# A change to a kernel

A Trainium2 kernel in raw Bass. Each change is traced through the code before it is run; then its result is given, and at the end why.

## The inputs

From the reference program:

~~~python
D_MODEL = 1024
BATCH = 1
SEQ = 256
DEPTH = 1
N_HEADS = 8
HEAD_DIM = 128
ATTN_WIDTH = N_HEADS * HEAD_DIM
ROPE_THETA = 10000.0
IDX_HEADS = 8
IDX_DIM = 64
IDX_TOPK_MAX = 256
Q_BLOCK = 32
SGU_GROUPS = 8
SGU_WIDTH = 1024
SGU_GROUP_DIM = SGU_WIDTH // SGU_GROUPS
CHUNK = 128
N_GROUPS = 4
EXPERTS_PER_GROUP = 8
N_EXPERTS = N_GROUPS * EXPERTS_PER_GROUP
TOP_K_INNER = 2
D_EXPERT = 256
NORM_EPS = 1e-6
SPLIT_SIZES = (ATTN_WIDTH, ATTN_WIDTH, ATTN_WIDTH,
               IDX_HEADS * IDX_DIM, IDX_DIM, IDX_HEADS,
               SGU_WIDTH, SGU_WIDTH,
               D_MODEL, D_MODEL)
D_IN_PROJ = sum(SPLIT_SIZES)
HEAD_DIM_2 = 64
A_HEADS = 4
B_HEADS = 4
C_HEADS = 8
C_KV_HEADS = 2
A_W = A_HEADS * HEAD_DIM_2
B_W = B_HEADS * HEAD_DIM_2
C_QW = C_HEADS * HEAD_DIM_2
C_KVW = C_KV_HEADS * HEAD_DIM_2
N_BRANCH = 3
IN_SIZES = (A_W, A_W, A_W, B_W, B_W, B_W, B_HEADS, C_QW, C_KVW, C_KVW, D_MODEL, D_MODEL, D_MODEL)
IN_COLS = sum(IN_SIZES)
MOBA_BLOCK = 256
def setup_inputs(seed=0):
    out = dict(first_inputs(seed))
    for name, value in second_inputs(seed + 1).items():
        if name != "x":
            out[name + "_2"] = value
    return out
def setup_inputs(seed=0):
    import zlib
    import numpy as np
    out = dict(_drawn_inputs(seed))
    spreads = {}
    factors = {'sgu_norm_g': 2.796,
     'b_router_group': 4.862,
     'b_router_expert': 3.831,
     'ln1_2': 2.712,
     'sinks_2': 5.041,
     'conv_b_2': 3.824,
     'ln2_2': 3.273}
    for name, (base, spread) in spreads.items():
        noise = np.random.default_rng([zlib.crc32(name.encode()), seed]).standard_normal(out[name].shape)
        drawn = base * np.exp(spread * noise) if base else spread * noise
        out[name] = __import__('jax').numpy.asarray(drawn.astype(out[name].dtype))
    for name, factor in factors.items():
        out[name] = (out[name] * factor).astype(out[name].dtype)
    return out
~~~

## The kernel

This version passes the check below. Parts that the changes do not touch are left out, as marked.

~~~python
import numpy as np
import concourse.bass as bass
from concourse import mybir
from contextlib import ExitStack
P = 128
S = 256
NT = S // P
D = 1024
KT = D // P
HEADS = 8
IDX_HEADS = 8
IDX_DIM = 64
# ... lines 13 to 15 left out
EXPERTS = 32
FE = 256
BANK = 512
UNIT = 512
STAGES = 2
QUAD = 4
TOPK_ROUNDS = SELECT // 8
POOL_SPLITS = (("pc", 0), ("wo2", 0))
CAP = P // QUAD
QUADS = EXPERTS // QUAD
# ... lines 26 to 140 left out
    for half in range(2):
        steps.append({"op": "split", "unit": units_one, "half": half})
    for half in range(2):
# ... lines 144 to 208 left out
        after = next(n for n, s in enumerate(steps) if (s.get("kind"), s.get("i")) == behind)
# ... lines 210 to 232 left out
def two_blocks(nc, a, out):
# ... lines 234 to 239 left out
    with ctx:
        def sb(name, shape, dt=fp32):
            return ctx.enter_context(nc.sbuf_tensor(name, shape, dt))
        def sem(name):
            return ctx.enter_context(nc.semaphore(name))
# ... lines 245 to 249 left out
        def at_kib(name, kib, shape, dt=fp32):
            return nc.alloc_sbuf_tensor_at(name, shape, dt, offset=base + int(kib * KIB))
# ... lines 252 to 260 left out
        h_tok = at_kib("h_tok", 96, [P, NT, D])
        x_hi = at_kib("x_hi", 104, [P, KT, S], r32)
        x_lo = at_kib("x_lo", 112, [P, KT, S], r32)
        qk = at_kib("qk", 120, [P, 2 * KT * S])
# ... lines 265 to 269 left out
        v_tok = at_kib("v_tok", 136, [P, NT, D])
# ... lines 271 to 273 left out
        sv = at_kib("sv", 152, [P, NT * D])
        sv_tok = sv[:, :].rearrange("p (t d) -> p t d", t=NT)
        gate_sv = sv[:, :].rearrange("p (f t) -> p f t", t=S)
        down_hi = at_kib("down_hi", 152, [P, 2 * D], r32)
        gate_ga = at_kib("gate_ga", 160, [P, KT, S])
        sgu_bias = gate_ga[:, 4:8, :].rearrange("p f t -> p (f t)")
        down_lo = at_kib("down_lo", 160, [P, 2 * D], r32)
        down_hi9 = at_kib("down_hi9", 32, [P, 2 * D], r32)
# ... lines 282 to 290 stand in the diff
        rope_a = mreg[:, 0:2 * BANK].rearrange("p (b n) -> p b n", b=2)
        rope_b = mreg[:, 2 * BANK:4 * BANK].rearrange("p (b n) -> p b n", b=2)
# ... lines 293 to 297 left out
        sgu_raw = oreg[:, 0:D].rearrange("p (g s) -> p g s", g=8)
        sgu_wt = oreg[:, D:2 * D].rearrange("p (g t) -> p g t", g=8)
# ... lines 300 to 336 left out
        ss, ms, rstd, nwt, half_neg, ss_g, rstd2, scale_q = [cell(NT) for _ in range(8)]
# ... lines 338 to 343 left out
        rows_a, rows_b = qk[:, 0:P], qk[0:88, P:2 * P]
        rel_lhs, bucket = qk[0:34, 2 * P:2 * P + 12], qk[0:34, 512:512 + SKEW]
        rel_row = qk[0:12, 1024:1024 + SKEW]
        raw_group = qk[:, 1536:1568].rearrange("p (k n) -> p k n", n=GROUPS)
        raw_expert = qk[:, 1568:1824].rearrange("p (k n) -> p k n", n=EXPERTS)
# ... lines 349 to 353 left out
        chosen, inside, left, weight, rank, gate = [choice[:, 1, 64 * n:64 * n + 64].rearrange("p (t e) -> p t e", t=NT) for n in range(6)]
        gmax, best, neg_g, neg_v, gsum, den, most = [choice[:, 0, 320 + 2 * n:322 + 2 * n] for n in range(7)]
# ... lines 356 to 361 stand in the diff
        act_feat = qk[:, 2304:2560].rearrange("p (f c) -> p f c", f=2)
        y_slots = qk[:, 2560:3584]
        x_feat = [qk[:, c:c + D].rearrange("p (k t) -> p k t", k=KT) for c in (2560, 768)]
        square_junk = qk[:, 1792:2304]
        conv = qk[:, 0:2048].rearrange("p (b m t) -> p b m t", b=2, m=4)
        silu_ff = qk[:, 2048:3072].rearrange("p (b n) -> p b n", b=2)
        ps = ctx.enter_context(nc.psum_tensor("ps", [P, 8, BANK], fp32))
        bias_rows = nc.dram_tensor("bias_rows", [12, COPIES, SKEW], fp32).ap()
        loaded = [sem(f"loaded{n}") for n in range(STAGES)]
        first_in, scat0, rstd2_ready = sem("first_in"), sem("scat0"), sem("rstd2_ready")
        xn_ready, xn_hi = sem("xn_ready"), sem("xn_hi")
# ... lines 373 to 379 stand in the diff
        gain2_in, turns_ready = sem("gain2_in"), sem("turns_ready")
        gain_in, vec_in, tab_in, misc_in, pos_in = sem("gain_in"), sem("vec_in"), sem("tab_in"), sem("misc_in"), sem("pos_in")
        x_in = [sem(f"x_in{n}") for n in range(NT)]
        bias_out, bias_in, normf_in, lnf_in, out_done = sem("bias_out"), sem("bias_in"), sem("normf_in"), sem("lnf_in"), sem("out_done")
# ... lines 384 to 386 left out
        dve_done, act_done, pool_done = sem("dve_done"), sem("act_done"), sem("pool_done")
# ... lines 388 to 400 left out
        gated, pab_added, merged_ready, h_ready = sem("gated"), sem("pab_added"), sem("merged_ready"), sem("h_ready")
        sel_ready, npass_ready = sem("sel_ready"), sem("npass_ready")
# ... lines 403 to 409 stand in the diff
        down_a, down_b, y_a, y_b, scattered = sem("down_a"), sem("down_b"), sem("y_a"), sem("y_b"), sem("scattered")
        scaled, squares_g, ms_ready, rstd_ready = sem("scaled"), sem("squares_g"), sem("ms_ready"), sem("rstd_ready")
# ... lines 412 to 423 left out
            def step(self, ins):
                self.n += 1
                ins.then_inc(self.done, 1)
                self.eng.wait_ge(self.done, self.n)
# ... lines 428 to 442 left out
        def wait_split(eng, n, half=1):
# ... lines 444 to 490 left out
        def interleaved(x, t, s):
            return x[:, t, :].rearrange("p (s q k) -> p s k q", s=2, k=4)[:, s, :, :]
        def by_tile(x, t, s):
            return x[:, t, :].rearrange("p (s k q) -> p s k q", s=2, k=4)[:, s, :, :]
        moe_up = [moe_ring[:, n, :].rearrange("p (e k c) -> p e k c", e=QUAD, k=4) for n in range(2)]
        moe_down = moe_ring[:, 2, :].rearrange("p (e f c) -> p e f c", e=QUAD, f=2)
        up_last = [x[:, n, :, :].rearrange("p f c -> p (f c)").rearrange("p (k c) -> p k c", c=UNIT)
# ... lines 498 to 503 stand in the diff
                return up_odd[:, j, :, :] if j < 2 else (up_odd_c, up_odd_d)[j - 2][:, :, :]
            return moe_up[half][:, j, :, :]
        def expert_down(p, j, last=False):
# ... lines 507 to 515 left out
        def _(eng):
# ... lines 517 to 523 left out
            def load(n):
# ... lines 525 to 528 left out
                elif name in first:
                    c = first[name] + i * UNIT
                    eng.dma_start(staged3(n), w_in[:, :, c:c + UNIT]).then_inc(full, 16)
                elif name in ("wa", "wb", "wo", "wo2"):
                    w = {"wa": wa, "wb": wb, "wo": wo, "wo2": wo2}[name]
                    eng.dma_start(staged3(n), w[:, :, i * UNIT:(i + 1) * UNIT]).then_inc(full, 16)
# ... lines 535 to 543 left out
                elif name in ("qka", "kbvb"):
                    c = {"qka": 0, "kbvb": 1024}[name]
                    eng.dma_start(staged3(n), w_in2[:, :, c:c + UNIT]).then_inc(full, 16)
# ... lines 547 to 552 left out
                elif name == "g2":
                    c = GATE0 + i * UNIT
                    eng.dma_start(staged3(n), w_in2[:, :, c:c + UNIT]).then_inc(full, 16)
# ... lines 556 to 565 left out
            for t in range(NT):
                eng.dma_start(h_tok[:, t, :], x_view[:, t, :]).then_inc(x_in[t], 16)
# ... lines 568 to 574 left out
            def small_loads():
# ... lines 576 to 581 left out
                eng.dma_start(sgu_bias, a["sgu_b"][0].rearrange("g t -> (g t)").unsqueeze(0).broadcast_to([P, D])).then_inc(misc_in, 16)
# ... lines 583 to 585 left out
                eng.dma_start(b_router[:, 0:GROUPS], a["b_router_group"].broadcast_to([P, GROUPS])).then_inc(misc_in, 16)
                eng.dma_start(b_router[:, GROUPS:], a["b_router_expert"].broadcast_to([P, EXPERTS])).then_inc(misc_in, 16)
                eng.dma_start(b_f, a["b_f_2"].broadcast_to([P, HEADS_B])).then_inc(misc_in, 16)
                eng.dma_start(sinks, a["sinks_2"].broadcast_to([P, HEADS_C])).then_inc(misc_in, 16)
# ... lines 590 to 600 stand in the diff
                    src = w_down[:, e, :, :].rearrange("p e f n -> p (e f n)")
                    eng.dma_start(expert_down(p, j, last).rearrange("p f n -> p (f n)"), src).then_inc(down_last_in if last else moe_in[2 + p], 16)
            def load_rest(it0):
                def next_quad(i, p):
# ... lines 605 to 611 stand in the diff
                        next_quad(i, p)
                        load_down(i * 2 + 2 + p, p)
# ... lines 614 to 620 stand in the diff
                if n == STAGES:
                    row_loads()
# ... lines 623 to 627 left out
                if n == units_one - 2:
                    eng.wait_ge(pj_full, where["wa", 3] + 1)
                    load_up(1, 1, 0, low)
# ... lines 631 to 633 left out
            load_up(0, 0, 0, low)
            eng.wait_ge(merged_ready, 4)
            load_up(1, 1, 0, high)
            wait_split(eng, units_one - 1)
            load_up(0, 0, 0, high)
            eng.wait_ge(pj_full, units[units_one - 2]["read"])
            load_up(0, 0, 1, low)
# ... lines 641 to 643 left out
            eng.wait_ge(wo_read, 2)
            load_down(1, 1, range(3, 4))
# ... lines 646 to 651 stand in the diff
            with eng.If(passes > 1):
                with eng.Fori(1, passes) as r:
                    eng.wait_ge(up_a, r * QUADS)
                    load_up(0, 0, 0)
                    load_up(1, 1, 0)
                    eng.wait_ge(down_b, r * QUADS - 1)
# ... lines 658 to 663 stand in the diff
                if n == units_one + STAGES:
                    eng.wait_ge(down_b, passes * QUADS)
                if n == units_one + STAGES + 1:
                    eng.wait_ge(bias_out, 16)
                    for p in range(0, P, COPIES):
                        skewed = bass.AP(bias_rows.tensor, P - 1 - p, [[SKEW - 1, COPIES], [COPIES * SKEW, 12], [1, S]])
# ... lines 670 to 675 stand in the diff
                    wait_split(eng, n - STAGES)
                load(n)
# ... lines 678 to 692 left out
            eng.wait_ge(dve_split, 12)
# ... lines 694 to 698 left out
            eng.dma_start(wide_g2, a["ln_f_2"].unsqueeze(0).broadcast_to([P, D])).then_inc(lnf_in, 16)
# ... lines 700 to 707 left out
        def _(eng):
            mm = eng.matmul
# ... lines 710 to 730 left out
            def fill_pj(s):
# ... lines 732 to 738 left out
                if kind in ("wo", "wo2") and i == 0:
                    for k in range(0, KT, 2):
                        coming.append((k, lambda k=k: eng.wait_ge(dve_split, (4 if kind == "wo" else 8) + k // 2 + 1)))
# ... lines 742 to 757 left out
                elif kind == "wa":
                    if i == 0:
                        eng.wait_ge(dve_split, 4)
# ... lines 761 to 908 left out
            def router_logits(bank, t):
                for k in range(KT):
                    last = mm(ps[:, bank, 0:GROUPS + EXPERTS], x_feat[t][:, k, :], w_router[:, k, :], start=(k == 0), stop=(k == KT - 1))
                return last
            def route():
                at = where["lg", 0]
                def residual(t, hf):
                    b = 2 * t + hf
                    eng.wait_ge(at_free[b], (at - b) // 4 + 1)
                    eng.wait_ge(h_ready, 3 + t)
                    mm(ps[:, 4 + b, :], ident[:, :], h_tok[:, t, hf * BANK:(hf + 1) * BANK], start=True, stop=False,
# ... lines 920 to 928 stand in the diff
                eng.wait_ge(sel_ready, 1)
                eng.wait_ge(h_ready, 4)
                mm(ps[:, 2, 0:32], tri[:, 0:P], chosen[:, 0, :], start=True, stop=True).then_inc(rank_full, 1)
                for k in range(4):
                    last = eng.transpose(ps[:, 0, k * P:(k + 1) * P], interleaved(h_tok, 1, 1)[:, k, :], ident[:, :])
                last.then_inc(xt_full, 1)
                residual(0, 1)
                wait_read(eng, "at", "xt", 1)
# ... lines 937 to 943 stand in the diff
                mm(ps[:, 2, 32:64], tri[:, P:S], chosen[:, 0, :], start=True, stop=False)
                mm(ps[:, 2, 32:64], tri[:, 0:P], chosen[:, 1, :], start=False, stop=True)
                mm(ps[:, 2, 64:96], tri[:, P:S], chosen[:, 0, :], start=True, stop=False)
# ... lines 947 to 953 stand in the diff
            def residual_into_psum(t):
# ... lines 955 to 958 left out
                for hf in range(2):
                    mm(ps[:, 4 + 2 * t + hf, :], ident[:, :], h_tok[:, t, hf * BANK:(hf + 1) * BANK],
# ... lines 961 to 983 left out
            def gather(it, freed):
                eng.wait_ge(pick_ready, it + 1)
                eng.wait_ge(y_a, freed)
# ... lines 987 to 996 stand in the diff
                eng.wait_ge(act_ready, it + 1)
                for half in range(2):
                    if half == 1:
                        if not final:
                            gather(it + 1, it + 1)
                        eng.wait_ge(gate_pick_ready, it + 1)
                        eng.wait_ge(actf_ready, it + 1)
# ... lines 1004 to 1007 left out
                    eng.wait_ge((xg_a, xg_b)[half], it + 1)
# ... lines 1009 to 1017 stand in the diff
                            last = mm(ps[CAP * j:CAP * (j + 1), 2, :], xg[p][:, k, CAP * j:CAP * (j + 1)],
                                      expert_up(p, half, j, final)[:, kk, :], start=(k == 0), stop=(k == KT - 1),
                                      skip_group_check=True)
                    last.then_inc((up_a, up_full)[half], 1)
                eng.wait_ge(act_ready, it + 2)
# ... lines 1023 to 1025 left out
                eng.wait_ge(actf_ready, it + 2)
                if not final:
                    eng.wait_ge(xg_b, it + 2)
                if final:
                    eng.wait_ge(down_last_in, r * 64 + 64)
                elif p == 0:
                    eng.wait_ge(moe_in[2], it * 32 + 64)
                else:
                    eng.wait_ge(moe_in[3], r * (32 * (QUADS - 2)) + q * 32 + 32)
# ... lines 1035 to 1041 left out
                eng.wait_ge(spread_ready, it + 1)
                for t in range(NT):
                    for half in range(2):
                        if t == 0:
                            eng.wait_ge((y_a, y_b)[half], it + 2)
# ... lines 1047 to 1122 left out
        def _(eng):
            act = eng.activation
            chain = Chain(eng, act_done)
            eng.dma_start(pos_i, a["positions"][0:1, :].broadcast_to([P, S])).then_inc(pos_in, 16)
            eng.dma_start(freq, a["c_freq"]).then_inc(pos_in, 16)
            def squares_of(i, t):
# ... lines 1129 to 1132 left out
                act(xs_tok[:, t, :], h_tok[:, t, :], ACT.Square, accum_out=ss[:, t:t + 1]).then_inc(squares, 1)
            def between(t):
# ... lines 1135 to 1138 left out
                act(junk[:, t, :], h_tok[:, t, :], ACT.Square, accum_out=ss_g[:, t:t + 1]).then_inc(squares_g, 1)
            def norm(i):
# ... lines 1141 to 1148 left out
                for b in range(4):
                    eng.wait_ge(norm_tr, 4 * (0, None, 1, 2)[i] + b + 1)
                    for m in range(2):
                        k = 2 * b + m
                        act((raw_hi if i == 2 else x_hi)[:, k, :], ps[:, norm_bank(i, b), m * S:(m + 1) * S], ACT.Copy,
                            scale=vec[:, g0 + k:g0 + k + 1]).then_inc(xf_act, 1)
            def split(n, half):
# ... lines 1156 to 1161 left out
                act(split_pair(n)[0][:, cols], staged(n)[:, cols], ACT.Copy).then_inc(hi_ready, 1)
            def split_tiles(hi, src, f):
                act(hi[:, f:f + 2, :], src[:, f:f + 2, :], ACT.Copy).then_inc(act_split, 1)
            def evac_pj(s):
# ... lines 1166 to 1171 left out
                if kind == "v":
                    act(v_tok[:, i % 2, (i // 2) * BANK:(i // 2 + 1) * BANK], src, ACT.Copy).then_inc(free, 1)
# ... lines 1174 to 1177 left out
                elif kind == "ga":
                    if i == 2:
                        eng.wait_ge(mixed, 4)
                    act(gate_ga[:, 2 * i:2 * i + 2, :], two, ACT.Tanh, scale=0.5).then_inc(free, 1)
                elif kind == "gb":
                    if i == 0:
                        eng.wait_ge(at_full, where["mix", 3] + 1)
                    act(gate_sv[:, 2 * i:2 * i + 2, :], two, ACT.Tanh, scale=0.5).then_inc(free, 1)
                elif kind == "g2":
                    dst = (su, gate_sv, gate_ga)[i // 4]
                    j = i % 4
                    act(dst[:, 2 * j:2 * j + 2, :], two, ACT.Tanh, scale=0.5).then_inc(free, 1)
# ... lines 1190 to 1195 left out
                elif kind == "qka" and i == 0:
                    act(qk2_feat[:, 0:2, :], two, ACT.Copy).then_inc(free, 1)
                elif kind == "kbvb":
                    if i == 1:
                        act(v_tok[:, :, 384:640], two, ACT.Copy).then_inc(free, 1)
                    else:
                        act(qk2_feat[:, 6:8, :], two, ACT.Copy).then_inc(free, 1)
                elif kind == "qbkc":
                    f, tiles = ((4, 2), (12, 1))[i]
                    act(qk2_feat[:, f:f + tiles, :], two[:, 0:tiles, :], ACT.Copy).then_inc(free, 1)
                elif kind == "qc":
                    act(qk2_feat[:, 8 + 2 * i:10 + 2 * i, :], two, ACT.Copy).then_inc(free, 1)
            def evac_at(s):
# ... lines 1209 to 1211 left out
                if kind == "xt":
                    half_square(i % 2, i // 2)
                    eng.wait_ge(at_full, n + 1)
                    act(x_feat[i % 2][:, 4 * (i // 2):4 * (i // 2) + 4, :], src.rearrange("p (k t) -> p k t", k=4), ACT.Copy).then_inc(free, 1)
# ... lines 1216 to 1220 left out
                elif kind == "xn":
                    eng.wait_ge(at_full, n + 1)
                    for m in range(2):
                        k = 2 * i + m
                        act(x_hi[:, k, :], src[:, m * S:(m + 1) * S], ACT.Copy, scale=vec[:, C_LN1 + k:C_LN1 + k + 1]).then_inc(xn_hi, 1)
                elif kind == "rrow":
                    eng.wait_ge(at_full, n + 1)
                    act(r_row[:, :], src[:, 0:S], ACT.Copy).then_inc(free, 1)
                elif kind == "sguw":
                    eng.wait_ge(at_full, n + 1)
                    act(sgu_wt[:, 4 * i:4 * i + 4, :], src.rearrange("p (g t) -> p g t", g=4), ACT.Copy).then_inc(free, 1)
# ... lines 1232 to 1241 left out
                elif kind == "pt":
# ... lines 1243 to 1245 left out
                    act(ptb[:, i % 2, :], src[:, 0:384], ACT.Copy).then_inc(free, 1)
                elif kind == "av":
                    eng.wait_ge(at_full, n + 1)
                    if i < HEADS:
                        act(ya_hi[:, i, :], src[:, 0:S], ACT.Copy).then_inc(av_hi, 1)
                    else:
                        act(o2_hi[:, out2(i - HEADS)[1], :], src[:, 0:S], ACT.Copy).then_inc(av_hi, 1)
# ... lines 1253 to 1260 left out
            def half_square(t, s):
                eng.wait_ge(h_ready, 2 * s + t + 1)
                if (t, s) != (0, 0):
                    eng.wait_ge(half_squares, 2 * s + t)
                act(square_junk, h_tok[:, t, s * BANK:(s + 1) * BANK], ACT.Square, scale=D ** -0.5,
# ... lines 1266 to 1284 stand in the diff
                        it = r * QUADS + q
                        eng.wait_ge(spread_full, it + 2)
                        eng.wait_ge(scattered, it + 1)
                        act(spread, ps[:, 3, 0:S], ACT.Copy).then_inc(spread_ready, 1)
                        eng.wait_ge(up_full, it + 1)
                        act(silu_g, ps[:, 2, 0:S], ACT.Silu).then_inc(silu_ready, 1)
                        eng.wait_ge(act_tr, it + 1)
                        act(act_feat, ps[:, 3, S:2 * S].rearrange("p (f c) -> p f c", f=2), ACT.Copy).then_inc(actf_ready, 1)
                        eng.wait_ge(down_a, it + 1)
                        act(y_slots[:, 0:BANK], ps[:, 0, :], ACT.Copy).then_inc(y_a, 1)
# ... lines 1295 to 1300 left out
            def log_sigmoid():
                eng.wait_ge(exp_f, 1)
                act(lf2, logf, ACT.Exp, scale=-1.0).then_inc(exp_f, 1)
                eng.wait_ge(exp_f, 3)
                act(lf2, lf2, ACT.Ln).then_inc(ln_f, 1)
            def ff_split_up(u, p):
# ... lines 1307 to 1311 left out
                for half in range(2):
                    cols = slice(half * KT * UNIT // 2, (half + 1) * KT * UNIT // 2)
                    act(ff_pair(1 - p)[0][:, cols], ff_stage(p)[:, cols], ACT.Copy).then_inc(ff_hi, 1)
            def ffn():
                def split_down(u, p):
# ... lines 1317 to 1321 left out
                    act(ff_down_pair(u)[0], ff_down_stage(p), ACT.Copy).then_inc(ffd_hi, 1)
                def unit(u, p):
# ... lines 1324 to 1338 left out
                    act(act_hi[:, p, :, :].rearrange("p m t -> p (m t)"), silu_ff[:, p, :], ACT.Copy).then_inc(ff_act_hi, 1)
# ... lines 1340 to 1354 left out
            for s in steps:
# ... lines 1356 to 1387 left out
                elif s["op"] == "last":
                    eng.wait_ge(rstd_ready, 2)
                    eng.wait_ge(scaled, 5)
                    act(y_tok[:, 1, BANK:D], h_tok[:, 1, BANK:D], ACT.Copy, scale=rstd[:, 1:2]).then_inc(y_ready[1], 1)
# ... lines 1392 to 1394 left out
        def _(eng):
            tt, ts, stt = eng.tensor_tensor, eng.tensor_scalar, eng.scalar_tensor_tensor
# ... lines 1397 to 1403 left out
            def norm_tile(i, t):
# ... lines 1405 to 1407 left out
                ts(xs_tok[:, t, :], h_tok[:, t, :], rstd[:, one], None, ALU.mult).then_inc(xs_ready, 1)
# ... lines 1409 to 1423 left out
            def split(n, half):
# ... lines 1425 to 1428 left out
                tt(lo[:, cols], staged(n)[:, cols], hi[:, cols].bitcast(fp32), ALU.subtract).then_inc(lo_ready, 1)
            splits = [0]
            def split_tiles(lo, src, hi, f):
                splits[0] += 1
                eng.wait_ge(act_split, splits[0])
                tt(lo[:, f:f + 2, :], src[:, f:f + 2, :], hi[:, f:f + 2, :].bitcast(fp32), ALU.subtract).then_inc(dve_split, 1)
            def ff_split_up(u, p, halves=range(2)):
                for half in halves:
# ... lines 1437 to 1439 left out
                    tt(lo[:, cols], ff_stage(p)[:, cols], hi[:, cols].bitcast(fp32), ALU.subtract).then_inc(ff_lo, 1)
# ... lines 1441 to 1489 left out
            def evac_pj(s):
# ... lines 1491 to 1540 left out
                elif kind == "qka" and i == 1:
                    eng.wait_ge(pj_full, n + 1)
                    tt(qk2_feat[:, 2:4, :], two, r_row[:, :].unsqueeze(1).broadcast_to([P, 2, S]), ALU.mult).then_inc(free, 1)
# ... lines 1544 to 1547 left out
                    step(ts(lf2, lf2, 1.0, None, ALU.add))
# ... lines 1549 to 1552 left out
            def router_weights():
                eng.wait_ge(router_in, 32)
                eng.wait_ge(gain2_in, 32)
                gain = gain2.unsqueeze(2)
                tt(w_router[:, :, 0:GROUPS], raw_group, gain.broadcast_to([P, KT, GROUPS]), ALU.mult)
                tt(w_router[:, :, GROUPS:], raw_expert, gain.broadcast_to([P, KT, EXPERTS]), ALU.mult).then_inc(router_ready, 1)
            def first_rstd(t):
# ... lines 1560 to 1566 stand in the diff
                inner = lambda x: x.rearrange("p (g e) -> p g e", g=GROUPS)
                step(stt(lg[:, t, :], src[:, 0:GROUPS + EXPERTS], rstd[:, one], b_router, ALU.mult, ALU.add))
# ... lines 1569 to 1571 left out
                step(stt(g_cell[0][:, t, :], g, gmax[:, one], falling[:, 0:GROUPS], ALU.is_equal, ALU.mult))
                step(eng.tensor_reduce(best[:, one], g_cell[0][:, t, :], X, ALU.max))
                step(ts(g_cell[2][:, t, :], g_cell[0][:, t, :], best[:, one], 2e30, ALU.is_equal, ALU.mult))
                step(stt(inner(inside[:, t, :]), g_cell[2][:, t, :].unsqueeze(2).broadcast_to([P, GROUPS, PER_GROUP]), 1e30, inner(e),
                         ALU.subtract, ALU.min))
                step(eng.max(top8[:, t, :], inside[:, t, :]))
                pair = top2[:, 8 * t:8 * t + 8]
                step(eng.tensor_copy(pair[:, 0:2], top8[:, t, 0:2]))
# ... lines 1580 to 1590 stand in the diff
                eng.wait_ge(spread_full, it + 1)
                for t in range(NT):
                    of = gate[:, t, experts].unsqueeze(2).broadcast_to([P, QUAD, CAP])
                    last = tt(pick_gate[:, t, :, :], pick[:, t, :, :], of, ALU.mult)
                last.then_inc(gate_pick_ready, 1)
            def copy_gathered(it, p):
                for half in range(2):
                    eng.wait_ge((gather_a, gather_b)[half], it + 1)
                    g2 = gain2[:, 4 * half:4 * half + 4].unsqueeze(2).broadcast_to([P, 4, P])
                    tt(xg[p][:, 4 * half:4 * half + 4, :], ps[:, half, :].rearrange("p (k c) -> p k c", k=4), g2,
                       ALU.mult).then_inc((xg_a, xg_b)[half], 1)
# ... lines 1602 to 1608 stand in the diff
                eng.wait_ge(lg_full, 1)
# ... lines 1610 to 1616 stand in the diff
                eng.sem_inc(gates_in, 1)
                copy_gathered(0, 0)
                flat = lambda x: x.rearrange("p t e -> p (t e)")
                eng.wait_ge(gates_exp, 4)
                step(tt(flat(gate), flat(chosen), flat(weight), ALU.mult))
                step(eng.tensor_reduce(den, gate, X, ALU.add))
                step(tt(den, den, gsum, ALU.mult))
                step(eng.reciprocal(den, den))
                for t in range(NT):
                    last = ts(gate[:, t, :], gate[:, t, :], den[:, t:t + 1], None, ALU.mult)
# ... lines 1627 to 1631 left out
            def evac_at(s):
# ... lines 1633 to 1651 left out
                elif kind == "av":
# ... lines 1653 to 1659 left out
                    tt(lo, src[:, 0:S], hi.bitcast(fp32), ALU.subtract).then_inc(free, 1)
# ... lines 1661 to 1687 left out
                elif kind == "qk":
# ... lines 1689 to 1697 left out
                    else:
# ... lines 1699 to 1705 left out
                        else:
                            of = [scale_q[:, t:t + 1] if kind2 == "a" else SCALE2 for t in range(NT)]
# ... lines 1708 to 1759 left out
            def sgunorm():
# ... lines 1761 to 1772 left out
                step(ts(ms, mv[:, :, 1], EPS, None, ALU.add))
                eng.sem_inc(sgu_var, 1)
                eng.wait_ge(sgu_pow, 1)
                newton(rstd, ms, nwt)
                for t in range(NT):
                    ts(sv_tok[:, t, :], sv_tok[:, t, :], mv[:, t, 0:1], rstd[:, t:t + 1], ALU.subtract, ALU.mult).then_inc(sgu_normed, 1)
            def moe():
# ... lines 1780 to 1786 stand in the diff
                def products(it):
                    eng.wait_ge(silu_ready, it + 1)
                    tt(act_tok, silu_g, ps[:, 2, S:2 * S], ALU.mult).then_inc(act_ready, 1)
                    eng.wait_ge(down_b, it + 1)
                    eng.tensor_copy(y_slots[:, BANK:2 * BANK], ps[:, 1, :]).then_inc(y_b, 1)
                def quads(it0):
                    with eng.Fori(0, QUADS // 2 - 1) as i:
# ... lines 1794 to 1796 left out
                    gathered(it0 + QUADS - 1, QUADS - 1, 1)
# ... lines 1798 to 1801 left out
                with eng.If(passes > 1):
                    with eng.Fori(1, passes) as r:
                        flat = rank.rearrange("p t e -> p (t e)")
                        ts(flat, flat, float(CAP), None, ALU.subtract).then_inc(pos_updated, 1)
# ... lines 1806 to 1808 left out
                eng.wait_ge(normf_in, 16)
                eng.wait_ge(scat0, passes * QUADS)
                tt(h_tok[:, 0, :], ps[:, 4:6, :].rearrange("p b n -> p (b n)"), wide_g[:, :], ALU.mult).then_inc(scaled, 1)
                eng.wait_ge(scattered, passes * QUADS + 1)
                eng.wait_ge(scaled, 1)
                for hf in range(2):
                    half = slice(hf * BANK, (hf + 1) * BANK)
                    tt(h_tok[:, 1, half], ps[:, 6 + hf, :], wide_g[:, half], ALU.mult).then_inc(scaled, 1)
            def ffn():
                def split_down(u, p):
                    eng.wait_ge(ffd_hi, u + 1)
                    hi, lo = ff_down_pair(u)
                    tt(lo, ff_down_stage(p), hi.bitcast(fp32), ALU.subtract).then_inc(ffd_lo, 1)
                def unit(u, p):
# ... lines 1823 to 1841 left out
                    tt(flat(act_lo), silu_ff[:, p, :], flat(act_hi).bitcast(fp32), ALU.subtract).then_inc(ff_act_lo, 1)
# ... lines 1843 to 1859 left out
            def between_norm():
# ... lines 1861 to 1871 left out
                for t in range(NT):
                    ts(xs_tok[:, t, :], h_tok[:, t, :], rstd2[:, t:t + 1], None, ALU.mult).then_inc(xn_ready, 1)
# ... lines 1874 to 1879 left out
            def last_norm(t):
# ... lines 1881 to 1886 left out
                ts(y_tok[:, t, 0:n], h_tok[:, t, 0:n], rstd[:, one], None, ALU.mult).then_inc(y_ready[t], 1)
# ... lines 1888 to 1922 left out
        def _(eng):
# ... lines 1924 to 1939 left out
            def power(count, tile=slice(0, NT)):
                eng.wait_ge(squares, count)
                step(eng.tensor_scalar(ms[:, tile], ss[:, tile], 1.0 / D, EPS, ALU.mult, ALU.add))
                eng.tensor_tensor(rstd[:, tile], ms[:, tile], half_neg[:, tile], ALU.pow).then_inc(pow_ready, 1)
# ... lines 1944 to 1954 left out
            for s in steps:
# ... lines 1956 to 1980 left out
                elif s["op"] == "route" or (kind, i) == ("xt", 2):
                    t = 1 if s["op"] == "route" else 0
                    one = slice(t, t + 1)
                    eng.wait_ge(half_squares, 3 + t)
                    step(eng.tensor_tensor(ms[:, one], ss_half[:, 2 * t:2 * t + 1], ss_half[:, 2 * t + 1:2 * t + 2], ALU.add))
                    step(eng.tensor_scalar(ms[:, one], ms[:, one], EPS, None, ALU.add))
                    eng.tensor_tensor(rstd[:, one], ms[:, one], half_neg[:, one], ALU.pow).then_inc(router_pow, 1)
# ... lines 1988 to 2000 left out
                elif kind == "relbias":
                    eng.wait_ge(relrow_ready, 1)
                    eng.dma_start(bias_rows, rel_row.unsqueeze(1).broadcast_to([12, COPIES, SKEW])).then_inc(bias_out, 16)
# ... lines 2004 to 2013 left out
                elif s["op"] == "sgunorm":
                    eng.wait_ge(sgu_var, 1)
                    eng.tensor_tensor(rstd, ms, half_neg, ALU.pow).then_inc(sgu_pow, 1)
# ... lines 2017 to 2039 left out
~~~

## The check

Each version is built for the chip and then run in the instruction-level simulator with its race detector on. The run must end, and the outputs must be finite and agree with the reference within bounds. A version can fail by a data race, a semaphore race, a deadlock, NaN or inf, wrong values, a read of memory that it has not written, or a refusal by the build. The simulator fills memory that was never written with NaN and refuses most reads of bytes that still belong to an earlier tile.

## Change 1, to the kernel above

~~~diff
--- before.py
+++ after.py
@@ -282,9 +282,10 @@
         down_lo9 = at_kib("down_lo9", 40, [P, 2 * D], r32)
         y_tok = at_kib("y_tok", 104, [P, NT, D])
         y_junk = at_kib("y_junk", 112, [P, NT, D])
-        wide_g = at_kib("wide_g", 100, [P, D])
+        wide_g = at_kib("wide_g", 176, [P, D])
         choice = at_kib("choice", 192, [P, NT, D])
         mreg = at_kib("mreg", 168, [P, NT * D])
+        up_extra = at_kib("up_extra", 168, [P, KT // 2, UNIT])
         xs_tok = mreg[:, :].rearrange("p (t d) -> p t d", t=NT)
         junk = mreg[:, :].rearrange("p (t d) -> p t d", t=NT)
         merged = mreg[:, :].rearrange("p (f t) -> p f t", t=S)
@@ -356,6 +357,7 @@
         far = 4096.0
         pick = qk[:, 0:256].rearrange("p (t e c) -> p t e c", t=NT, e=QUAD)
         pick_gate = qk[:, 256:512].rearrange("p (t e c) -> p t e c", t=NT, e=QUAD)
+        pick_x = qk[:, 3584:3840].rearrange("p (t e c) -> p t e c", t=NT, e=QUAD)
         spread = qk[:, 512:768]
         xg = [qk[:, 768:1792].rearrange("p (k c) -> p k c", k=KT), at_kib("xg_odd", 198, [P, KT, P])]
         silu_g, act_tok = qk[:, 1792:2048], qk[:, 2048:2304]
@@ -373,7 +375,7 @@
         hi_ready, lo_ready, pool_lo_ready = sem("hi_ready"), sem("lo_ready"), sem("pool_lo_ready")
         act_split, dve_split = sem("act_split"), sem("dve_split")
         router_in, router_ready, rows_ready = sem("router_in"), sem("router_ready"), sem("rows_ready")
-        half_squares, router_pow, router_rstd, routed_xs = sem("half_squares"), sem("router_pow"), sem("router_rstd"), sem("routed_xs")
+        half_squares, router_pow = sem("half_squares"), sem("router_pow")
         xt_full, xt_copied, lg_full, rank_full = sem("xt_full"), sem("xt_copied"), sem("lg_full"), sem("rank_full")
         wo_read = sem("wo_read")
         first_picked, residual_in, gates_in, gates_exp = sem("first_picked"), sem("residual_in"), sem("gates_in"), sem("gates_exp")
@@ -403,7 +405,8 @@
         pos_updated = sem("pos_updated")
         moe_in = [sem(f"moe_in{n}") for n in range(5)]
         up_last_in, down_last_in = sem("up_last_in"), sem("down_last_in")
-        pick_ready, gate_pick_ready = sem("pick_ready"), sem("gate_pick_ready")
+        turn_in = [sem("turn_in0"), sem("turn_in1")]
+        pick_made, pick_ready, gate_pick_ready = sem("pick_made"), sem("pick_ready"), sem("gate_pick_ready")
         gather_a, gather_b, spread_full, spread_ready = sem("gather_a"), sem("gather_b"), sem("spread_full"), sem("spread_ready")
         xg_a, xg_b, up_a, up_full = sem("xg_a"), sem("xg_b"), sem("up_a"), sem("up_full")
         silu_ready, act_ready, act_tr, actf_ready = sem("silu_ready"), sem("act_ready"), sem("act_tr"), sem("actf_ready")
@@ -498,6 +501,8 @@
                    for x in (down_odd_a, down_odd_b) for n in range(2)]
         down_last = [moe_up[1][:, j, :, :].rearrange("p k c -> p (k c)").rearrange("p (f c) -> p f c", c=D) for j in range(QUAD)]
         def expert_up(p, half, j, last=False):
+            if (p, half, j) == (1, 1, 0):
+                return up_extra[:, :, :]
             if last and half == 1:
                 return up_last[j]
             if (p, half) == (1, 0):
@@ -590,11 +595,18 @@
             w_up = a["w_expert_in"][0].rearrange("e (s p k) n -> s p e k n", s=2, p=P)
             w_down = a["w_expert_out"][0].rearrange("e (p f) n -> p e f n", p=P)
             low, high = range(0, 2), range(2, 4)
+            lead, others = range(0, 1), range(1, 4)
             def load_up(q, p, half, experts=range(QUAD), last=False):
                 for j in experts:
                     e = slice(q * QUAD + j, q * QUAD + j + 1) if isinstance(q, int) else bass.ds(q * QUAD + j, 1)
                     src = w_up[half][:, e, :, :].rearrange("p e k n -> p (e k n)")
-                    eng.dma_start(expert_up(p, half, j, last).rearrange("p k n -> p (k n)"), src).then_inc(up_last_in if last else moe_in[4 if (p, half) == (1, 0) else half], 16)
+                    if half == 1 and j == 0:
+                        landed = turn_in[p]
+                    elif last:
+                        landed = up_last_in
+                    else:
+                        landed = moe_in[4 if (p, half) == (1, 0) else half]
+                    eng.dma_start(expert_up(p, half, j, last).rearrange("p k n -> p (k n)"), src).then_inc(landed, 16)
             def load_down(q, p, experts=range(QUAD), last=False):
                 for j in experts:
                     e = slice(q * QUAD + j, q * QUAD + j + 1) if isinstance(q, int) else bass.ds(q * QUAD + j, 1)
@@ -605,7 +617,8 @@
                     eng.wait_ge(up_a, i * 2 + 1 + p + it0)
                     load_up(i * 2 + 2 + p, p, 0)
                     eng.wait_ge(up_full, i * 2 + 1 + p + it0)
-                    load_up(i * 2 + 1 + p, 1 - p, 1)
+                    load_up(i * 2 + 1 + p, 1 - p, 1, others)
+                    load_up(i * 2 + 2 + p, p, 1, lead)
                     eng.wait_ge(down_b, i * 2 + 1 + p + it0)
                 with eng.Fori(0, QUADS // 2 - 2) as i:
                     for p in range(2):
@@ -614,7 +627,7 @@
                 next_quad(QUADS // 2 - 2, 0)
                 load_down(QUADS - 2, 0)
                 next_quad(QUADS // 2 - 2, 1)
-                load_up(QUADS - 1, 1, 1, last=True)
+                load_up(QUADS - 1, 1, 1, others, last=True)
                 eng.wait_ge(up_full, QUADS - 1 + it0)
                 load_down(QUADS - 1, 1, last=True)
             for n in range(units_one):
@@ -646,6 +659,8 @@
             eng.wait_ge(pj_full, units[units_one - 1]["read"])
             load_up(0, 0, 1, high)
             load_down(1, 1, range(2, 3))
+            eng.wait_ge(dve_split, 8)
+            load_up(1, 1, 1, lead)
             load_rest(0)
             eng.wait_ge(npass_ready, 1)
             passes = eng.value_load(npass_i[0:1, 0:1], min_val=1, max_val=S // CAP)
@@ -658,6 +673,7 @@
                     load_down(0, 0)
                     eng.wait_ge(down_b, r * QUADS)
                     load_up(0, 0, 1)
+                    load_up(1, 1, 1, lead)
                     load_down(1, 1)
                     load_rest(r * QUADS)
             for n in range(units_one, len(units)):
@@ -670,6 +686,7 @@
                         eng.dma_start(bias2[p:p + COPIES], skewed).then_inc(bias_in, 16)
                 if n == units_one:
                     eng.wait_ge(y_b, passes * QUADS)
+                    eng.dma_start(wide_g[:, :], a["norm_f_g"].unsqueeze(0).broadcast_to([P, D])).then_inc(normf_in, 16)
                 elif n == units_one + 1:
                     eng.wait_ge(up_a, passes * QUADS)
                 elif n > units_one + STAGES:
@@ -920,9 +937,8 @@
                        skip_group_check=True).then_inc(residual_in, 1)
                 def gather_of(half, t):
                     for kk in range(4):
-                        k = 4 * half + kk
-                        last = mm(ps[:, half, kk * P:(kk + 1) * P], xs_tok[:, t, k * P:(k + 1) * P],
-                                  pick[:, t, :, :].rearrange("p e c -> p (e c)"), start=(t == 0 and kk == 0), stop=(t == 1),
+                        last = mm(ps[:, half, kk * P:(kk + 1) * P], interleaved(h_tok, t, half)[:, kk, :],
+                                  pick_x[:, t, :, :].rearrange("p e c -> p (e c)"), start=(t == 0 and kk == 0), stop=(t == 1),
                                   skip_group_check=True)
                     return last
                 residual(0, 0)
@@ -937,7 +953,6 @@
                 eng.wait_ge(xt_copied, 1)
                 router_logits(3, 1).then_inc(lg_full, 1)
                 eng.wait_ge(first_picked, 1)
-                eng.wait_ge(routed_xs, 1)
                 for half in range(2):
                     gather_of(half, 0)
                 eng.wait_ge(sel_ready, 2)
@@ -947,7 +962,6 @@
                 mm(ps[:, 2, 64:96], tri[:, P:S], chosen[:, 1, :], start=False, stop=True).then_inc(rank_full, 1)
                 residual(1, 0)
                 eng.wait_ge(pick_ready, 1)
-                eng.wait_ge(routed_xs, 2)
                 for half in range(2):
                     gather_of(half, 1).then_inc((gather_a, gather_b)[half], 1)
                 residual(1, 1)
@@ -987,10 +1001,9 @@
                 eng.wait_ge(y_b, freed)
                 for half in range(2):
                     for kk in range(4):
-                        k = 4 * half + kk
                         for t in range(NT):
-                            last = mm(ps[:, half, kk * P:(kk + 1) * P], xs_tok[:, t, k * P:(k + 1) * P],
-                                      pick[:, t, :, :].rearrange("p e c -> p (e c)"), start=(t == 0), stop=(t == 1))
+                            last = mm(ps[:, half, kk * P:(kk + 1) * P], interleaved(h_tok, t, half)[:, kk, :],
+                                      pick_x[:, t, :, :].rearrange("p e c -> p (e c)"), start=(t == 0), stop=(t == 1))
                     last.then_inc((gather_a, gather_b)[half], 1)
             def quad(r, q, p, final=False):
                 it = r * QUADS + q
@@ -1009,9 +1022,11 @@
                     if half == 0:
                         eng.wait_ge(moe_in[(0, 4)[p]], it * 32 + (64, 32)[p])
                     elif final:
-                        eng.wait_ge(up_last_in, r * 64 + 64)
+                        eng.wait_ge(up_last_in, r * 48 + 48)
                     else:
-                        eng.wait_ge(moe_in[1], r * (64 * (QUADS - 1)) + q * 64 + 64)
+                        eng.wait_ge(moe_in[1], r * (48 * (QUADS - 1)) + q * 48 + 48)
+                    if half == 1:
+                        eng.wait_ge(turn_in[p], it * 8 + (16, 8)[p])
                     for kk in range(4):
                         k = 4 * half + kk
                         for j in range(QUAD):
@@ -1266,19 +1281,11 @@
                     accum_out=ss_half[:, 2 * t + s:2 * t + s + 1]).then_inc(half_squares, 1)
             def route():
                 half_square(1, 1)
-                for t in range(NT):
-                    eng.wait_ge(router_rstd, t + 1)
-                    for s in range(2):
-                        last = act(by_tile(xs_tok, t, s), interleaved(h_tok, t, s), ACT.Copy, scale=rstd[:, t:t + 1])
-                    last.then_inc(routed_xs, 1)
                 eng.wait_ge(gates_in, 1)
                 for t in range(NT):
                     act(weight[:, t, :], inside[:, t, :], ACT.Exp, bias=neg_v[:, t:t + 1]).then_inc(gates_exp, 1)
                     act(g_cell[1][:, t, :], lg[:, t, 0:GROUPS], ACT.Exp, bias=neg_g[:, t:t + 1],
                         accum_out=gsum[:, t:t + 1]).then_inc(gates_exp, 1)
-                eng.wait_ge(residual_in, 4)
-                eng.wait_ge(routed_xs, NT)
-                eng.dma_start(wide_g[:, :], a["norm_f_g"].unsqueeze(0).broadcast_to([P, D])).then_inc(normf_in, 16)
             def moe():
                 def quads(r):
                     with eng.Fori(0, QUADS) as q:
@@ -1560,7 +1567,6 @@
                 eng.wait_ge(router_pow, t + 1)
                 one = slice(t, t + 1)
                 newton(rstd[:, one], ms[:, one], nwt[:, one])
-                eng.sem_inc(router_rstd, 1)
             def choose(t, src, free):
                 one = slice(t, t + 1)
                 g, e = lg[:, t, 0:GROUPS], lg[:, t, GROUPS:]
@@ -1580,11 +1586,13 @@
                 step(eng.match_replace(left[:, t, :], pair, inside[:, t, :], -3e38))
                 step(ts(chosen[:, t, :], left[:, t, :], -2e38, None, ALU.is_le))
                 eng.sem_inc(sel_ready, 1)
-            def pick_slots(t, q):
+            def pick_slots(t, q, it):
                 experts = slice(q * QUAD, q * QUAD + QUAD) if isinstance(q, int) else bass.ds(q * QUAD, QUAD)
                 slots = iota32.unsqueeze(1).broadcast_to([P, QUAD, CAP])
                 of = rank[:, t, experts].unsqueeze(2).broadcast_to([P, QUAD, CAP])
-                return tt(pick[:, t, :, :], slots, of, ALU.is_equal)
+                tt(pick[:, t, :, :], slots, of, ALU.is_equal).then_inc(pick_made, 1)
+                eng.wait_ge(pick_made, it * 2 + t + 1)
+                return ts(pick_x[:, t, :, :], pick[:, t, :, :], rstd[:, t:t + 1], None, ALU.mult)
             def pick_gates(it, q):
                 experts = slice(q * QUAD, q * QUAD + QUAD) if isinstance(q, int) else bass.ds(q * QUAD, QUAD)
                 eng.wait_ge(pick_ready, it + 1)
@@ -1602,7 +1610,7 @@
             def route():
                 eng.wait_ge(rank_full, 1)
                 step(stt(rank[:, 0, :], chosen[:, 0, :], far, ps[:, 2, 0:32], ALU.mult, ALU.add))
-                pick_slots(0, 0).then_inc(first_picked, 1)
+                pick_slots(0, 0, 0).then_inc(first_picked, 1)
                 eng.wait_ge(xt_full, 1)
                 eng.tensor_copy(x_feat[1][:, 4:8, :], ps[:, 0, :].rearrange("p (k t) -> p k t", k=4)).then_inc(xt_copied, 1)
                 first_rstd(1)
@@ -1610,7 +1618,7 @@
                 choose(1, ps[:, 3, :], None)
                 eng.wait_ge(rank_full, 2)
                 step(stt(rank[:, 1, :], chosen[:, 1, :], far, ps[:, 2, 32:64], ALU.mult, ALU.add))
-                pick_slots(1, 0).then_inc(pick_ready, 1)
+                pick_slots(1, 0, 0).then_inc(pick_ready, 1)
                 step(eng.tensor_reduce(most[:, 0:1], ps[:, 2, 64:96], X, ALU.max))
                 step(ts(neg_v, top8[:, :, 0], -1.0, None, ALU.mult))
                 step(ts(neg_g, gmax, -1.0, None, ALU.mult))
@@ -1780,7 +1788,7 @@
                 def gathered(it, q, p):
                     eng.wait_ge(gate_pick_ready, it)
                     for t in range(NT):
-                        last = pick_slots(t, q)
+                        last = pick_slots(t, q, it)
                     last.then_inc(pick_ready, 1)
                     copy_gathered(it, p)
                     pick_gates(it, q)
~~~

### Trace

**Step 1. Hunks in order.**
- `wide_g` moves from KiB 100 to KiB 176, and `up_extra` [P, 4, 512] is new at KiB 168.
- `pick_x` is new, at `qk[:, 3584:3840]`.
- `router_rstd` and `routed_xs` go; `turn_in` (two semaphores) and `pick_made` come.
- `expert_up(1, 1, 0)` now names `up_extra`, before the `last` test.
- `load_up` sends half 1, j 0 to `turn_in[p]`; others keep `up_last_in` or `moe_in`.
- `next_quad` splits the half 1 load into `others` and `lead`; the last load takes `others`; prologue and pass loop each add one `lead` load.
- The `norm_f_g` DMA moves from ACT to the sync queue at `n == units_one`.
- PE gathers read `interleaved(h_tok, t, half)[:, kk, :]` against `pick_x`, without the `routed_xs` waits.
- The PE waits in `quad` change to 48s, plus `turn_in`.
- ACT loses the scaled copy, two waits and the DMA.
- DVE `first_rstd` loses an increment, and `pick_slots` gains `it`, a self wait and a multiply.

**Step 2. Does the new gather compute the same numbers?** The old copy put `interleaved(h_tok, t, s)` into `by_tile(xs_tok, t, s)`, so feature tile 4s+k held elements (s, q, k) over q. The old stationary slice k = 4*half+kk is thus `interleaved(h_tok, t, half)[:, kk, :]`, 128 elements at step 4 floats within a partition. The scale `rstd[:, t]` belongs to the token, which is the partition of both operands, so moving it to `pick_x` leaves every product sum the same up to rounding. The same strided view already feeds `eng.transpose`, and dim 0 is still the partition step. Values agree.

**Step 3. Is `rstd` ready and stable for `pick_slots`?** `pick_slots(0, 0, 0)` follows `choose(0)`, whose `stt` already used `rstd[:, 0:1]`. `pick_slots(1, 0, 0)` follows `first_rstd(1)` and `choose(1, ...)`. Pool's route power writes only `rstd[:, 1:2]`, and DVE waits `router_pow, t + 1`. During the quads no printed line writes `rstd`. Later norms take their squares only after DVE has raised `scaled`, which comes after its last pick. The newton body is unseen, but `choose` consumes its result through a stepped instruction before the new reader of tile 1.

**Step 4. Does `pick_made` count right?** Each call adds 1. At it=0 the calls bring 1 and 2 against waits 0*2+0+1=1 and 0*2+1+1=2. At it=1: 3 and 4 against 3 and 4. At it=7: 15 and 16; the next pass starts at it=8 with 17. The wait stands between the write of `pick` and its read, which matters because the Trainium skill's VectorE page says the DRAIN does not make a same-engine read-after-write safe. The multiply takes one SBUF tensor and a [P,1] scalar: legal.

**Step 5. Can DVE overwrite `pick_x` while PE still gathers?** Before the next `gathered`, `copy_gathered(it, p)` waits `gather_a` and `gather_b` at it+1, both on the last gather matmuls. So the earlier reads are complete. In the other direction `first_picked` and `pick_ready` now sit on the multiply, the later of the two writes, and `pick_gates` waits `pick_ready` too. Both directions hold.

**Step 6. Who else uses `qk[:, 3584:3840]`?** `qk` has 4096 columns. `y_slots` and `x_feat[0]` are 2560:3584, `act_feat` ends at 2560, and `silu_ff` ends at 3072. Lines 349 to 353 are left out; `w_router` is placed out of sight, and it is live when `pick_slots(0, 0, 0)` writes, since `router_logits(3, 1)` comes later. No printed range meets the new one. This stays a risk without a finding.

**Step 7. Is `h_tok` intact for every gather?** It spans KiB 96 to 104. Old `wide_g` at 100 lay on tile 1, hence the move. The first gather comes after `eng.wait_ge(h_ready, 4)`, which covers both tiles and halves. The first write is DVE's `tt(h_tok[:, 0, :], ...)` after `scat0 >= passes * QUADS`, and by then DVE itself waited for the last gathers. The removed ACT wait `residual_in, 4` protected only the old overwrite. Bank 0 still has `xt_copied`; bank 1 was never guarded by the data of `routed_xs`, and `h_ready` 4 stands before it.

**Step 8. Is KiB 168 to 176 free for `up_extra`?** 4*512*4 = 8192 bytes, precisely `mreg`. `merged` is split for `wo` with counts 5 to 8 of `dve_split`, as `fill_pj` waits `4 + k // 2 + 1`. The new lead load waits `dve_split, 8`; DVE waits `act_split` for each, so ACT's reads are covered too. The routing copy into `xs_tok`, formerly the next writer, is removed along with all its readers. Later `junk` and `xs_tok` writes belong to norms after the scaled `h_tok`, so after the last up matmul.

**Step 9. Run the lead and other loads.** Prologue: quad 0 gives `turn_in[0]`=16 and `moe_in[1]`=48; quad 1's lead gives `turn_in[1]`=16.
- i=0, p=0, after `up_full` 1: quad 1 others (96), quad 2 lead in `moe_up[1]` slot 0 (`turn_in[0]`=32).
- i=0, p=1, after `up_full` 2: quad 2 others (144), quad 3 lead in `up_extra` (32).
- i=2, p=1, after `up_full` 6: quad 6 others (336), quad 7 lead (64).
- Last: quad 7 others, `up_last_in`=48.

PE waits: it=0 needs 16, it=1 needs 8+8=16, it=2 needs 32, it=7 needs 64, it=8 needs 80. A pass adds 64 to each `turn_in`, then 16, so 80 is met. `moe_in[1]` needs q*48+48, 336 at q=6, and r*336 onward. All match.

**Step 10. Could one fill another's count or overwrite a live slot?** Quad 4's lead increments `turn_in[0]` only after `up_full` 3, when quad 2 has passed its wait. The same holds for parity 1 through `up_full` 2, 4 and 6. `moe_up[1]` slot 0 is refilled after its quad's `up_full`; `down_last` fills it after `up_full` 7, when quad 6 has finished. In the pass loop both loads come after `down_b, r * QUADS`. No two DMAs in flight share a `turn_in` semaphore.

**Step 11. `wide_g` at KiB 176 to 180.** The DMA follows `y_b, passes * QUADS`, which is after the down matmuls of the last quad but one; the last quad reads `up_extra` and `down_last` in place of the slot there, so any expert weight there has been read. DVE waits `normf_in, 16` only after making that `y_b`; hence no cycle. `oreg` and later tenants are out of sight. The printed bias load waits `bias_out`, which follows the relative-row work in `qk`; its ordering after the multiply rests partly on unseen lines.

**Step 12. Leftovers.** No printed wait on `router_rstd` or `routed_xs` remains. The semaphore total grows by one; the total is unseen.

**Step 13. Weighing.** No printed line leads to a failure. The riskiest new access is the lead load of `up_extra` over `merged`, closed by `eng.wait_ge(dve_split, 8)`; behind it stand the unseen tenants of `pick_x` and of KiB 176. The forecast is a pass.

Verdict before the run: it passes the check (chance of passing: 81 in 100).

### Result

The version passed the check. It also gave the right result on a Trainium2 chip.

## Why change 1 passed

A near version failed with a data race:

~~~text
RaceCondition: Single-core race (core 0)
READ(qk_61) without proper synchronization with prior op WRITE(qk_61) which is DVE instruction #326, but this READ is only synchronized with DVE instructions through #324.
Prior Instruction I-7405 : DVE TensorTensor out=[dt.float32@qk_61_set:[[4096, 128], [1, 128]]] in=[dt.float32@small_93_set:[[288, 128], [0, 4], [1, 32]], dt.float32@choice_76_set:R[DVE_tmp_7412][[2048, 128], [1, 4], [0, 32]]] op=AluOpType.is_equal  update:S[dve_done]++1
[cut]
~~~

From that version to this one (the hunks that bear on the fault; 2 others are left out):

~~~diff
--- before.py
+++ after.py
@@ -407,5 +407,5 @@
         up_last_in, down_last_in = sem("up_last_in"), sem("down_last_in")
         turn_in = [sem("turn_in0"), sem("turn_in1")]
-        pick_ready, gate_pick_ready = sem("pick_ready"), sem("gate_pick_ready")
+        pick_made, pick_ready, gate_pick_ready = sem("pick_made"), sem("pick_ready"), sem("gate_pick_ready")
         gather_a, gather_b, spread_full, spread_ready = sem("gather_a"), sem("gather_b"), sem("spread_full"), sem("spread_ready")
         xg_a, xg_b, up_a, up_full = sem("xg_a"), sem("xg_b"), sem("up_a"), sem("up_full")
@@ -1587,9 +1587,10 @@
                 step(ts(chosen[:, t, :], left[:, t, :], -2e38, None, ALU.is_le))
                 eng.sem_inc(sel_ready, 1)
-            def pick_slots(t, q):
+            def pick_slots(t, q, it):
                 experts = slice(q * QUAD, q * QUAD + QUAD) if isinstance(q, int) else bass.ds(q * QUAD, QUAD)
                 slots = iota32.unsqueeze(1).broadcast_to([P, QUAD, CAP])
                 of = rank[:, t, experts].unsqueeze(2).broadcast_to([P, QUAD, CAP])
-                step(tt(pick[:, t, :, :], slots, of, ALU.is_equal))
+                tt(pick[:, t, :, :], slots, of, ALU.is_equal).then_inc(pick_made, 1)
+                eng.wait_ge(pick_made, it * 2 + t + 1)
                 return ts(pick_x[:, t, :, :], pick[:, t, :, :], rstd[:, t:t + 1], None, ALU.mult)
             def pick_gates(it, q):
@@ -1788,5 +1789,5 @@
                     eng.wait_ge(gate_pick_ready, it)
                     for t in range(NT):
-                        last = pick_slots(t, q)
+                        last = pick_slots(t, q, it)
                     last.then_inc(pick_ready, 1)
                     copy_gathered(it, p)
~~~

The easiest place to break was the new read after write on DVE inside `pick_slots`: `tt` writes `pick`, and `ts` at once reads it to make `pick_x`. The line that keeps it right is `eng.wait_ge(pick_made, it * 2 + t + 1)`. Its target grows with the trip: 1 and 2 at it=0, 3 and 4 at it=1, 15 and 16 at it=7.

The near version wrapped the `tt` in `step(...)`. The printed chain does `self.n += 1` in Python and then `self.eng.wait_ge(self.done, self.n)`. `gathered` also runs inside `eng.Fori`, whose body is emitted once, so the target stays a constant while `dve_done` keeps rising. From the second trip the wait is likely already met and orders nothing.

The message fits. The write is DVE instruction #326, an `is_equal` into `qk_61` whose input from `choice_76` has a register-held offset, and it carries `update:S[dve_done]++1`. The read is synchronized only through #324. The message does not print the reader; likely it is the `ts`.

The deciding rule, that a DVE read right behind the DVE write of the same bytes needs a real wait or an explicit drain, rests on the message and on the Trainium skill's VectorE page, which says the DRAIN does not make such a read safe. That a constant target goes stale in a loop comes from the code. Harm from the near version on a chip: not run.

The trace in hindsight. The forecast was right. Step 4 decided it: it recounted `pick_made` as 1, 2, then 3, 4, then 15, 16, and 17 at the next pass, and named the same-engine hazard. It did not say why a plain `step` would fail in the loop. Step 1 is false in "two waits": three ACT wait lines are removed, on `router_rstd`, `residual_in` and `routed_xs`. The counts in step 9 (48, 96, 144, 336; 16, 32, 64, 80) recount correctly. Steps 3, 6, 11 and 12 rested partly on left-out lines. The pass settles the placements at `qk[:, 3584:3840]` and KiB 176, and the semaphore total, for the build and the tested inputs.

To carry over. When a same-engine write and read are added to a helper that is also called inside a hardware loop, check that the wait's target advances with the trip. A count kept in Python is a constant there and may already be met.
